# A change to a kernel

A Trainium2 kernel in raw Bass. Each change is traced through the code before it is run; then its result is given, and at the end why.

## The inputs

From the reference program:

~~~python
D_MODEL = 1024
BATCH = 1
SEQ = 512
DEPTH = 2
N_HEADS = 16
HEAD_DIM = D_MODEL // N_HEADS
D_FF = -(-8 * D_MODEL // (3 * 256)) * 256
N_A_LAYERS = DEPTH // 2
N_B_LAYERS = DEPTH - N_A_LAYERS
BLOCK = 128
ROPE_THETA = 10000.0
NORM_EPS = 1e-6
DILATED_BRANCHES = ((128, 1), (512, 4), (2048, 16))
DEPTH_2 = 1
CHUNK = 64
D_SHORT = D_MODEL
D_CONF = D_MODEL
SHORT_K = 3
CONF_K = 31
D_FF_2 = -(-8 * D_MODEL // (3 * 256)) * 256
N_MOD = 6
EPS = 1e-6
LN_EPS = 1e-5
SPLITS = (D_SHORT, 2 * D_SHORT, 3 * D_SHORT,
          3 * D_SHORT + D_CONF, 3 * D_SHORT + 2 * D_CONF,
          3 * D_SHORT + 2 * D_CONF + D_MODEL)
D_IN = 3 * D_SHORT + 2 * D_CONF + 2 * D_MODEL
_drawn_inputs = setup_inputs
def setup_inputs(seed=0):
    out = dict(first_inputs(seed))
    for name, value in second_inputs(seed + 1).items():
        if name != "x":
            out[name + "_2"] = value
    return out
def setup_inputs(seed=0):
    import zlib
    import numpy as np
    out = dict(_drawn_inputs(seed))
    spreads = {}
    factors = {'norm_mix': 3.285,
     'norm_kv': 8.0,
     'norm_ffn': 2.92,
     'norm_final': 2.728,
     'norm_mix_g_2': 3.016,
     'conv_conf_b_2': 27.103,
     'conf_ln_g_2': 51.937,
     'conf_ln_b_2': 183.037,
     'norm_ffn_g_2': 3.701}
    for name, (base, spread) in spreads.items():
        noise = np.random.default_rng([zlib.crc32(name.encode()), seed]).standard_normal(out[name].shape)
        drawn = base * np.exp(spread * noise) if base else spread * noise
        out[name] = __import__('jax').numpy.asarray(drawn.astype(out[name].dtype))
    for name, factor in factors.items():
        out[name] = (out[name] * factor).astype(out[name].dtype)
    return out
~~~

## The kernel

This version passes the check below. Parts that the changes do not touch are left out, as marked.

~~~python
from contextlib import ExitStack
import numpy as np
import concourse.bass as bass
from concourse import mybir
F32 = mybir.dt.float32
F32R = mybir.dt.float32r
BF16 = mybir.dt.bfloat16
ALU = mybir.AluOpType
ACT = mybir.ActivationFunctionType
P = 128
SEQ = 512
D = 1024
KD = D // P
HEADS = 16
HD = 64
PAIRS = HEADS // 2
DFF = 2816
FT = DFF // P
PARTS = (8, 8, 6)
# ... lines 20 to 23 left out
BLK = 128
# ... lines 25 to 27 left out
U_WO = (12, 62)
U_FFN = (16, 66, 140)
U_CONF, U_SHORT, U_GA, U_GB, U_CO, U_OUT = 100, 108, 120, 128, 132, 136
ADA_TILES = PARTS[0] + KD + PARTS[1]
ROWS = 4
assert ADA_TILES * 2 == 48
U_END = U_FFN[2] + (2 * FT + len(PARTS) * KD) // 2
OFF_Q = {0: 0, 1: 128, 2: 384, 3: 768}
TRI = 1280
BANKS = 5
# ... lines 38 to 42 left out
C_ID, C_ONE, C_MASK, C_COS, C_SIN, C_COUNT = 0, 128, 256, 384, 896, 1408
C_ALL = C_COUNT + TRI
V_MIX0, V_MIX1, V_KV, V_FFN0, V_FFN1, V_FIN, V_MIX2, V_CB, V_LG, V_LB, V_FFN2, V_FIN2, V_C, V_ADA = (
    0, 8, 16, 24, 32, 40, 48, 56, 64, 72, 80, 88, 96, 104)
V_SW = V_ADA + 48
V_CW = V_SW + KD * SHORT_K
V_ALL = V_CW + KD * CONF_K
M_SH1, M_SC1, M_G1, M_SH2, M_SC2, M_G2 = 0, 8, 16, 24, 32, 40
# ... lines 51 to 70 left out
def wait(eng, sem, value):
    if isinstance(value, int) and value <= 0:
        return
    eng.wait_ge(sem, value)
# ... lines 75 to 78 left out
def loop(eng, lo, hi, body, peel=False):
# ... lines 80 to 84 left out
def build_program(nc, x_t, const_d, vec_d, stream, ada_w, c_row, out_t):
    with ExitStack() as ctx:
        def sb(name, shape, dt=F32, stack=ctx):
            return stack.enter_context(nc.sbuf_tensor(name, shape, dt))
        def sem(name):
            return ctx.enter_context(nc.semaphore(name))
        h = sb("h", [P, KD, SEQ])
        xh, xl = sb("xh", [P, KD, SEQ], F32R), sb("xl", [P, KD, SEQ], F32R)
        yh, yl = sb("yh", [P, KD, SEQ], F32R), sb("yl", [P, KD, SEQ], F32R)
        raw = [sb(f"raw{s}", [P, KD, P]) for s in range(2)]
        wh = [sb(f"wh{s}", [P, KD, P], F32R) for s in range(2)]
        wl = [sb(f"wl{s}", [P, KD, P], F32R) for s in range(2)]
        con = sb("con", [P, C_ALL])
        vec = sb("vec", [P, V_ALL])
        idb, maskb = sb("idb", [P, P], BF16), sb("maskb", [P, P], BF16)
        rstd = sb("rstd", [P, SEQ])
        ssum = sb("ssum", [P, SEQ])
        sq = [sb(f"sq{s}", [P, SEQ]) for s in range(2)]
        tmp = [sb(f"tmp{s}", [P, SEQ]) for s in range(2)]
        modc = sb("modc", [P, 48])
# ... lines 105 to 108 left out
        gmc = sb("gmc", [P, 16])
        mhalf, phalf = sb("mhalf", [P, 1]), sb("phalf", [P, 1])
        gfe = sb("gfe", [P, KD])
        epsc = sb("epsc", [P, 2])
        with ExitStack() as r:
# ... lines 114 to 119 stand in the diff
            qkv = [sb(f"qkv{i}", [P, SEQ], F32, r) for i in range(3)]
            vn = sb("vn", [P, NB, P], F32, r)
# ... lines 122 to 128 left out
        acc = sb("acc", [P, KD, SEQ])
        csb, sgt = sb("csb", [P, SEQ]), sb("sgt", [P, SEQ])
        cv = sb("cv", [P, PADS + SEQ])
        G = [ctx.enter_context(nc.psum_tensor(f"G{s}", [P, SEQ], F32)) for s in range(2)]
        Z = [ctx.enter_context(nc.psum_tensor(f"Z{s}", [P, SEQ], F32)) for s in range(BANKS)]
        O = ctx.enter_context(nc.psum_tensor("O", [P, SEQ], F32))
        in_vec, in_con = sem("in_vec"), sem("in_con")
        in_h = [sem(f"in_h{n}") for n in range(KD)]
        landed = [sem("landed0"), sem("landed1")]
        w_hi, w_lo = sem("w_hi"), sem("w_lo")
        used = sem("used")
        evac = [sem("evac0"), sem("evac1")]
# ... lines 141 to 143 left out
        sq_ready, sq_added = sem("sq_ready"), sem("sq_added")
        sq2_ready, sq2_added = sem("sq2_ready"), sem("sq2_added")
        stat = sem("stat")
# ... lines 147 to 153 stand in the diff
        gfe_sum, gfe_ready = sem("gfe_sum"), sem("gfe_ready")
# ... lines 155 to 168 left out
        silu, a_raw, a_hi, a_lo = sem("silu"), sem("a_raw"), sem("a_hi"), sem("a_lo")
# ... lines 170 to 179 left out
        mix_t, mix_hi, mix_lo = sem("mix_t"), sem("mix_hi"), sem("mix_lo")
        hg_ready = sem("hg_ready")
        done_d, done_p, stored = sem("done_d"), sem("done_p"), sem("stored")
        passed = sem("passed")
        block = ctx.enter_context(nc.Block())
        def f32(ap):
            return ap.bitcast(F32)
# ... lines 187 to 191 left out
        ones = con[:, C_ONE:C_ONE + P]
# ... lines 193 to 199 stand in the diff
        FIRST_V = Z[3]
        first_sq = [sp[:, c, :] for c in range(BANKS)] + [ez[:, c, :] for c in range(KD - BANKS)]
        @block.sync
        def _(eng):
            def load(u, s):
                wait(eng, w_lo, 2 * (u - 1) + s + 1)
                g = 2 * u + s
                src = stream[g] if isinstance(g, int) else stream[bass.ds(g, 1)].rearrange("a p k c -> (a p) k c")
                eng.dma_start(raw[s][:, :, :], src).then_inc(landed[s], 16)
# ... lines 209 to 220 left out
            for which in range(2):
# ... lines 222 to 238 left out
                u, j = u + KD // 2, j + KD
# ... lines 240 to 270 stand in the diff
                        wait_apart(eng, evac[s], u + 1, passed)
                        if gains is not None:
                            eng.activation(tile(xh, n), tile(h, n), ACT.Copy,
                                           scale=col(vec, gains + n)).then_inc(x_hi, 1)
                        if gains2 is not None:
                            eng.activation(tile(x2h, n), tile(h, n), ACT.Copy,
                                           scale=col(vec, gains2 + n)).then_inc(x2_hi, 1)
                        if fin:
                            wait_apart(eng, sq2_added, n + 1, passed)
# ... lines 280 to 298 stand in the diff
                    p = 2 * i + par
# ... lines 300 to 303 left out
                    def split(j):
# ... lines 305 to 336 left out
                    if layer == 0:
# ... lines 338 to 341 left out
                        split(0)
                        if attn:
# ... lines 344 to 350 stand in the diff
                        if attn:
# ... lines 352 to 383 left out
            def sum_ada(j, s):
                eng.wait_ge(ada_times, j + 1)
                eng.activation(araw[s][:, :], araw[s][:, :], ACT.Copy, accum_out=col(adac, j)).then_inc(ada_sum, 1)
# ... lines 387 to 395 stand in the diff
                            split_hi(v + 1, 1)
                            wait_apart(eng, a_raw, n + f + 1, passed)
                            eng.activation(tile(hid, n), af[:, :], ACT.Copy).then_inc(a_hi, 1)
                        else:
# ... lines 400 to 410 stand in the diff
                                sum_ada(ROWS * w + j + s, s)
                    else:
                        with eng.Fori(0, nt) as n:
                            unit(n)
                    u, f, j = u + nt, f + nt, j + nt
                    if part < len(PARTS) - 1:
                        with eng.Fori(0, KD // ROWS) as w:
                            for s in range(ROWS):
                                split_hi(ROWS // 2 * w + u + s // 2 + 1, s % 2)
                                if which < 2 and part == 0:
                                    sum_ada(ROWS * w + j + s, s)
# ... lines 422 to 440 stand in the diff
            for n in range(KD):
# ... lines 442 to 444 left out
                eng.activation(xh[:, n, :], h[:, n, :], ACT.Copy,
                               scale=vec[:, V_MIX0 + n:V_MIX0 + n + 1]).then_inc(x_hi, 1)
# ... lines 447 to 455 left out
            residual(U_WO[1], Q_FFN1, V_FFN1)
# ... lines 457 to 472 stand in the diff
                    def step(j):
# ... lines 474 to 527 left out
            with eng.Fori(U_CO, U_CO + KD // 2) as u:
                for s in range(2):
                    n = 2 * (u - U_CO) + s
                    split_hi(u + 1, s)
# ... lines 532 to 546 stand in the diff
                if isinstance(u, int) and u >= U_END:
# ... lines 548 to 558 stand in the diff
                        eng.wait_ge(used, 2 * u + s + 1)
                        if gate is None:
                            eng.tensor_tensor(tile(h, n), G[s][:, :], tile(h, n), ALU.add).then_inc(evac[s], 1)
                        else:
                            eng.scalar_tensor_tensor(tile(h, n), G[s][:, :], col(modc, gate + n), tile(h, n),
                                                     ALU.mult, ALU.add).then_inc(evac[s], 1)
                        split_lo(u + 1, s)
                        if gains is not None:
                            eng.wait_ge(evac[s], u + 1)
# ... lines 568 to 577 stand in the diff
                eng.tensor_scalar(var4[:, :], O[:, 0:NB], 1.0 / D, eps, ALU.mult, ALU.add).then_inc(var_ready, 1)
                eng.wait_ge(root_ready, r + 1)
                eng.tensor_tensor(tmp[0][:, :].rearrange("p (b t) -> p b t", b=NB),
                                  ident.unsqueeze(1).to_broadcast([P, NB, P]),
                                  root4[:, :].unsqueeze(2).to_broadcast([P, NB, P]), ALU.mult).then_inc(diag_ready, 1)
# ... lines 583 to 710 left out
            def ffn(which, last):
                u, f = U_FFN[which], FT * which
                for part, nt in enumerate(PARTS):
# ... lines 714 to 734 left out
                    if part < len(PARTS) - 1:
                        residual(u, gate=M_G2 if which == 2 else None)
# ... lines 737 to 752 stand in the diff
                    if i > 0:
# ... lines 754 to 760 stand in the diff
                    total = chain[k % 2][:, :]
# ... lines 762 to 810 left out
            def last_of_first(u):
                eng.wait_ge(ada_sum, 2 * half)
                eng.tensor_tensor(modc[:, half:2 * half], adac[:, half:2 * half], vec[:, V_ADA + half:V_ADA + 2 * half],
                                  ALU.add).then_inc(modc_ready, 1)
                eng.wait_ge(modc_ready, 2)
                for at, scale, gain in ((0, M_SC1, V_MIX2), (KD, M_SC2, V_FFN2)):
                    eng.scalar_tensor_tensor(gmc[:, at:at + KD], modc[:, scale:scale + KD], 1.0, vec[:, gain:gain + KD],
# ... lines 818 to 832 stand in the diff
                    n = 4 * t + m
                    u = U_CONF + n
                    eng.wait_ge(used, 2 * u + 2)
# ... lines 836 to 930 left out
            def mix(u):
                for s in range(2):
# ... lines 933 to 939 left out
                    eng.tensor_tensor(tmp[s][:, :], tmp[s][:, :], tile(ma, n), ALU.add).then_inc(mix_t, 1)
                    eng.wait_ge(mix_hi, n + 1)
# ... lines 942 to 955 stand in the diff
                eng.memset(ssum[:, :], 0.0).then_inc(ss_clear, 1)
                eng.wait_ge(ss_clear, count + 1)
            def add_square(s, count):
                eng.wait_ge(sq_ready, count + 1)
                wait(eng, sq_added, count)
                eng.tensor_tensor(ssum[:, :], ssum[:, :], sq[s][:, :], ALU.add).then_inc(sq_added, 1)
            def add_second(s, n):
                eng.wait_ge(sq2_ready, n + 1)
                eng.wait_ge(sq2_added, n + 2)
                eng.tensor_tensor(ssum2, ssum2, tmp[s][:, :], ALU.add).then_inc(sq2_added, 1)
            def add_round(rnd, second=False, but_last=False):
                with eng.Fori(0, KD // 2 - but_last) as i:
                    for s in range(2):
# ... lines 969 to 988 stand in the diff
                   .then_inc(root_ready, 1)
                clear(cleared)
# ... lines 991 to 1077 left out
            eng.memset(ssum2, 0.0).then_inc(sq2_added, 2)
            inverse_root(S_FFN1, 4)
# ... lines 1080 to 1089 stand in the diff
            split_lo(U_GB + 1, 0)
            inverse_root(S_VAR, 5)
            split_lo(U_GB + 1, 1)
            for u in (U_GB + 2, U_GB + 3, U_CO):
# ... lines 1094 to 1110 stand in the diff
                        if bank is None:
                            wait(eng, evac[s], u)
                    if ready is mod_lo:
# ... lines 1114 to 1124 stand in the diff
                        product(u, s, src_h, src_l, ready, before, kt)
            def both(u, src_h, src_l, ready, before):
                for k in range(KD):
                    for s in range(2):
                        product(u, s, src_h, src_l, ready, before, ks=[k])
            def statistic(ready, count, total=ssum, at=0):
                eng.wait_ge(ready, count)
# ... lines 1132 to 1144 stand in the diff
            def attention(layer):
                base = PAIRS * layer
                x_before = 2 * KD * layer
# ... lines 1148 to 1271 left out
                slot(PAIRS // 2, 0, gemm=False)
# ... lines 1273 to 1279 stand in the diff
                        spread_root(stat_idx)
                        product(u, 1, src_h, src_l, ready, x_before, ks=range(7, KD))
                        steps(u + 1, 1, src_h, src_l, ready, x_before)
                    elif part == 0:
                        both(u, src_h, src_l, ready, x_before)
                        steps(u + 1, nt - 1, src_h, src_l, ready, x_before)
                    if which < 2 and part == 0:
                        steps(u + 2, nt - 2, src_h, src_l, ready, x_before)
# ... lines 1288 to 1294 stand in the diff
                    product(U_WO[layer], s, yh, yl, o_lo, PAIRS * layer, ks=[KD - 1])
# ... lines 1296 to 1298 left out
            ffn(0, xh, xl, yh, yl, KD, S_FFN0, KD * (Q_FFN0 + 1))
# ... lines 1300 to 1336 stand in the diff
def ffn_tiles(gate, up, down):
    g, u, at = tiles(gate), tiles(up), 0
    out = []
    for nt in PARTS:
# ... lines 1341 to 1356 left out
    stream = np.concatenate(
        [turn(qkv_a[0:8], qkv_a[8:16], qkv_a[16:24]), tiles(a["w_o_a"][0])]
        + ffn_tiles(a["w_gate"][0], a["w_up"][0], a["w_down"][0])
        + [turn(tiles(a["w_q_b"][0]), kv[0:8], kv[8:16]), tiles(a["w_o_b"][0])]
        + ffn_tiles(a["w_gate"][1], a["w_up"][1], a["w_down"][1])
        + [turn(gl_c, v_c), turn(c_s, v_s, b_s), turn(g_a, tiles(a["w_short_out_2"][0])), g_b,
# ... lines 1363 to 1383 left out
    args.append(nc.dram_tensor("out_t", [P, KD, SEQ], F32, kind="ExternalOutput").ap())
# ... lines 1385 to 1387 left out
~~~

## The check

Each version is built for the chip and then run in the instruction-level simulator with its race detector on. The run must end, and the outputs must be finite and agree with the reference within bounds. A version can fail by a data race, a semaphore race, a deadlock, NaN or inf, wrong values, a read of memory that it has not written, or a refusal by the build. The simulator fills memory that was never written with NaN and refuses most reads of bytes that still belong to an earlier tile.

## Change 1, to the kernel above

~~~diff
--- before.py
+++ after.py
@@ -114,6 +114,10 @@
             stay = sb("stay", [P, BANKS, SEQ], F32, r)
         with ExitStack() as r:
             ma, sgb = sb("ma", [P, KD, SEQ], F32, r), sb("sgb", [P, KD, SEQ], F32, r)
+        with ExitStack() as r:
+            fraw = [sb(f"fraw{s}", [P, KD, P], F32, r) for s in range(2)]
+            fwh = [sb(f"fwh{s}", [P, KD, P], F32R, r) for s in range(2)]
+            fwl = [sb(f"fwl{s}", [P, KD, P], F32R, r) for s in range(2)]
         x2h, x2l = sb("x2h", [P, KD, SEQ], F32R), sb("x2l", [P, KD, SEQ], F32R)
         with ExitStack() as r:
             qh, ql, kh, kl = [sb(n, [P, SEQ], F32R, r) for n in ("qh", "ql", "kh", "kl")]
@@ -147,7 +151,8 @@
         var_ready, root_ready = sem("var_ready"), sem("root_ready")
         diag_ready, spread = sem("diag_ready"), sem("spread")
         rstd_ready = sem("rstd_ready")
-        wide, wide_rstd, wide_ln, wide_out = sem("wide"), sem("wide_rstd"), sem("wide_ln"), sem("wide_out")
+        wide, wide_rstd, wide_ln = sem("wide"), sem("wide_rstd"), sem("wide_ln")
+        half_used, half_evac, half_sq = sem("half_used"), sem("half_evac"), sem("half_sq")
         mod_t = sem("mod_t")
         mod_hi0, mod_x1, mod_hi1 = sem("mod_hi0"), sem("mod_x1"), sem("mod_hi1")
         mod_lo = [sem("mod_lo0"), sem("mod_lo1")]
@@ -193,7 +198,12 @@
         ssum2 = con[:, C_COUNT:C_COUNT + SEQ]
         Q_IN, Q_FFN0, Q_MID, Q_FFN1, Q_FIN, Q_VAR, Q_FFN2, Q_OUT = range(8)
         S_FFN0, S_MID, S_FFN1, S_MEAN, S_VAR = range(5)
-        W_IN, W_MIX2, W_FIN, W_FFN2, W_OUT = range(5)
+        W_IN, W_MIXA, W_FINA, W_MIXB, W_FINB, W_FFNA, W_FFNB, W_OUTA, W_OUTB = range(9)
+        R_IN, R_MIXA, R_MIXB, R_FIN, R_FFNA, R_FFNB, R_OUTA, R_OUTB = range(8)
+        J_MIX, J_FFN, J_OUT = range(3)
+        HALVES = (slice(0, SEQ // 2), slice(SEQ // 2, SEQ))
+        LATE = (Z[4], Z[3])
+        FIRST = (U_CONF, U_FFN[2])
         POOL_OUT = 3
         LAST_FILL = ({0: 0, 2: 1, 10: 8, 13: 10, 15: 11, 24: 14}, {0: 0, 4: 3, 12: 8, 15: 10, 17: 11, 24: 14})
         WF = Z[3]
@@ -240,31 +250,43 @@
                 with eng.Fori(0, PARTS[1] // ROWS) as w:
                     beside_up(w)
                 at = u + PARTS[1]
+            for u, free, value in ((U_CONF, used, 2 * U_WO[1]), (U_FFN[2], mix_t, KD)):
+                with eng.Fori(at, u) as v:
+                    load(v, 0)
+                    load(v, 1)
+                eng.wait_ge(free, value)
+                for s in range(2):
+                    eng.dma_start(fraw[s][:, :, :], stream[2 * u + s]).then_inc(landed[s], 16)
+                at = u + 1
             with eng.Fori(at, U_END) as v:
                 load(v, 0)
                 load(v, 1)
-            for n in (3, 0, 4, 1, 5, 2, 6, 7):
-                if n < POOL_OUT:
-                    eng.wait_ge(done_p, n + 1)
-                else:
-                    eng.wait_ge(done_d, n - POOL_OUT + 1)
-                eng.dma_start(out_t[:, n, :], h[:, n, :]).then_inc(stored, 16)
-            eng.wait_ge(stored, 16 * KD)
+            for half, cols in enumerate(HALVES):
+                for n in (3, 0, 4, 5, 1, 6, 7, 2):
+                    if n < POOL_OUT:
+                        eng.wait_ge(done_p, POOL_OUT * half + n + 1)
+                    else:
+                        eng.wait_ge(done_d, (KD - POOL_OUT) * half + n - POOL_OUT + 1)
+                    eng.dma_start(out_t[:, n, cols], h[:, n, cols]).then_inc(stored, 16)
+            eng.wait_ge(stored, 2 * 16 * KD)
         @block.scalar
         def _(eng):
-            def split_hi(u, s):
+            def split_hi(u, s, behind=1):
                 if isinstance(u, int) and u >= U_END:
                     return
                 wait(eng, landed[s], 16 * (u + 1))
-                wait(eng, used, 2 * (u - 1) + s + 1)
+                wait(eng, used, 2 * (u - behind) + s + 1)
                 eng.activation(wh[s][:, :, :], raw[s][:, :, :], ACT.Copy).then_inc(w_hi, 1)
+            def split_first(u, s):
+                eng.wait_ge(landed[s], 16 * (u + 1))
+                eng.activation(fwh[s][:, :, :], fraw[s][:, :, :], ACT.Copy).then_inc(w_hi, 1)
             def square(n, s, count, src, ready, value):
                 wait_apart(eng, ready, value, passed)
                 if not isinstance(count, int) or count > 1:
                     wait_apart(eng, sq_added, count - 1, passed)
                 eng.activation(sq[s][:, :], tile(src, n), ACT.Square).then_inc(sq_ready, 1)
-            def residual(u0, rnd, gains=None, gains2=None, fin=False, last=False):
-                def pair(u, store_gain=False):
+            def residual(u0, rnd, gains=None, gains2=None, fin=False, last=False, pairs=KD // 2):
+                def pair(u):
                     for s in range(2):
                         n = 2 * (u - u0) + s
                         split_hi(u + 1, s)
@@ -280,19 +302,33 @@
                             eng.activation(tmp[s][:, :], tile(h, n), ACT.Square,
                                            scale=col(gfe, n)).then_inc(sq2_ready, 1)
                         square(n, s, 8 * rnd + n, h, evac[s], u + 1)
-                        if store_gain:
+                        if last:
                             eng.activation(tile(acc, n), tile(h, n), ACT.Copy,
                                            scale=col(vec, V_FIN2 + n)).then_inc(hg_ready, 1)
-                with eng.Fori(u0, u0 + KD // 2 - last) as u:
-                    pair(u, last)
-                if last:
-                    pair(u0 + KD // 2 - 1)
-            def inverse_root(idx, total, out, eps, between):
+                with eng.Fori(u0, u0 + pairs) as u:
+                    pair(u)
+            def half_square(u, joint, rnd, s, half, second=False):
+                n, cols = KD - 2 + s, HALVES[half]
+                if half:
+                    eng.wait_ge(half_evac, 2 * joint + s + 1)
+                else:
+                    eng.wait_ge(evac[s], u + 1)
+                if second:
+                    eng.wait_ge(sq2_added, n + 1)
+                    eng.activation(tmp[s][:, cols], h[:, n, cols], ACT.Square, scale=gfe[:, n:n + 1]).then_inc(sq2_ready, 1)
+                    return
+                eng.wait_ge(sq_added, KD * rnd + n - 1)
+                sq_op = eng.activation(sq[s][:, cols], h[:, n, cols], ACT.Square)
+                if s and half:
+                    sq_op.then_inc(sq_ready, 2)
+                else:
+                    sq_op.then_inc(half_sq, 1)
+            def inverse_root(idx, rdx, total, out, eps, between, cols=slice(0, SEQ)):
                 eng.wait_ge(wide, idx + 1)
-                eng.activation(between[:, :], total[:, :], ACT.Ln, bias=epsc[:, eps:eps + 1],
+                eng.activation(between[:, cols], total[:, cols], ACT.Ln, bias=epsc[:, eps:eps + 1],
                                scale=1.0 / D).then_inc(wide_ln, 1)
-                eng.wait_ge(wide_ln, idx + 1)
-                eng.activation(out[:, :], between[:, :], ACT.Exp, scale=-0.5).then_inc(wide_rstd, 1)
+                eng.wait_ge(wide_ln, rdx + 1)
+                eng.activation(out[:, cols], between[:, cols], ACT.Exp, scale=-0.5).then_inc(wide_rstd, 1)
             def attention(layer):
                 base = PAIRS * layer
                 def slot(i, par, gemm=True, attn=True):
@@ -344,7 +380,7 @@
                             copy_turned(1, 1)
                         else:
                             eng.wait_ge(gfe_sum, 2)
-                            inverse_root(W_IN, O, rstd, 0, csb)
+                            inverse_root(W_IN, R_IN, O, rstd, 0, csb)
                             eng.preload_act_table_set("sigmoid_and_others")
                         if gemm:
                             copy_hi(qh, 0)
@@ -387,9 +423,10 @@
             def ffn(which, hid, last):
                 u, f = U_FFN[which], FT * which
                 for part, nt in enumerate(PARTS):
-                    def unit(n):
+                    def unit(n, split=True):
                         v = n + u
-                        split_hi(v + 1, 0)
+                        if split:
+                            split_hi(v + 1, 0)
                         if which < 2:
                             eng.wait_ge(evac[0], v + 1)
                             eng.activation(si[:, :], gs[:, :], ACT.Silu).then_inc(silu, 1)
@@ -400,11 +437,16 @@
                             eng.wait_ge(used, 2 * v + 1)
                             eng.wait_ge(evac[1], v)
                             eng.activation(sgt[:, :], G[0][:, :], ACT.Silu).then_inc(evac[0], 1)
-                            split_hi(v + 1, 1)
+                            if split:
+                                split_hi(v + 1, 1)
                             wait_apart(eng, evac[1], v + 1, passed)
                             eng.activation(tile(hid, n), csb[:, :], ACT.Copy).then_inc(a_hi, 1)
                     j = ADA_TILES * which + (PARTS[0] + KD) * part
-                    if which < 2 and part < 2:
+                    if which == 2 and part == 0:
+                        unit(0, False)
+                        with eng.Fori(1, nt) as n:
+                            unit(n)
+                    elif which < 2 and part < 2:
                         with eng.Fori(0, nt // ROWS) as w:
                             for s in range(ROWS):
                                 unit(ROWS * w + s)
@@ -422,19 +464,19 @@
                     else:
                         last(u)
                     u += KD // 2
-            def modulated(rnd, shift, hi):
-                r = KD // 2 * rnd
-                for i in range(KD // 2):
+            def modulated(rnd, half, shift, hi, pairs=range(KD // 2)):
+                r, cols = KD // 2 * (2 * rnd + half), HALVES[half]
+                for i in pairs:
                     n = 2 * i
                     eng.wait_ge(mod_t, 2 * (r + i) + 1)
-                    eng.activation(hi[:, n, :], Z[n % 4][:, :], ACT.Identity,
+                    eng.activation(hi[:, n, cols], Z[n % 4][:, cols], ACT.Identity,
                                    bias=modc[:, shift + n:shift + n + 1]).then_inc(mod_hi0, 1)
                     eng.wait_ge(mod_t, 2 * (r + i) + 2)
                     wait(eng, mod_lo[1], r + i)
-                    eng.activation(tmp[1][:, :], Z[1][:, :], ACT.Identity,
+                    eng.activation(tmp[1][:, cols], Z[1][:, cols], ACT.Identity,
                                    bias=modc[:, shift + n + 1:shift + n + 2]).then_inc(mod_x1, 1)
                     eng.wait_ge(mod_x1, r + i + 1)
-                    eng.activation(hi[:, n + 1, :], tmp[1][:, :], ACT.Copy).then_inc(mod_hi1, 1)
+                    eng.activation(hi[:, n + 1, cols], tmp[1][:, cols], ACT.Copy).then_inc(mod_hi1, 1)
             eng.preload_act_table_set("natural_log_exp_and_others")
             split_hi(0, 0)
             eng.wait_ge(in_vec, 16)
@@ -457,16 +499,34 @@
             def last_of_first(u):
                 eng.preload_act_table_set("natural_log_exp_and_others")
                 eng.wait_ge(gfe_ready, 1)
-                residual(u, Q_FIN, fin=True)
+                residual(u, Q_FIN, fin=True, pairs=KD // 2 - 1)
             ffn(1, yh, last_of_first)
-            inverse_root(W_MIX2, O, O, 1, rstd)
-            inverse_root(W_FIN, WF, WF, 0, csb)
-            modulated(0, M_SH1, xh)
-            with eng.Fori(U_CONF, U_CONF + KD) as u:
-                split_hi(u + 1, 0)
+            for s in range(2):
+                split_first(U_CONF, s)
+            for s in range(2):
+                half_square(U_CONF - 1, J_MIX, Q_FIN, s, 0, second=True)
+            for s in range(2):
+                half_square(U_CONF - 1, J_MIX, Q_FIN, s, 0)
+            half_square(U_CONF - 1, J_MIX, Q_FIN, 0, 1, second=True)
+            half_square(U_CONF - 1, J_MIX, Q_FIN, 0, 1)
+            inverse_root(W_MIXA, R_MIXA, O, rstd, 1, csb, HALVES[0])
+            modulated(0, 0, M_SH1, xh, pairs=(0,))
+            half_square(U_CONF - 1, J_MIX, Q_FIN, 1, 1, second=True)
+            half_square(U_CONF - 1, J_MIX, Q_FIN, 1, 1)
+            modulated(0, 0, M_SH1, xh, pairs=(1, 2, 3))
+            inverse_root(W_MIXB, R_MIXB, O, rstd, 1, csb, HALVES[1])
+            split_hi(U_CONF + 1, 0, behind=2)
+            modulated(0, 1, M_SH1, xh)
+            split_hi(U_CONF + 1, 1, behind=2)
+            inverse_root(W_FINB, R_FIN, Z[4], WF, 0, csb)
+            def gate_conf(u):
                 eng.wait_ge(used, 2 * u + 1)
                 eng.wait_ge(evac[1], u)
                 eng.activation(sgt[:, :], G[0][:, :], ACT.Sigmoid).then_inc(evac[0], 1)
+            gate_conf(U_CONF)
+            with eng.Fori(U_CONF + 1, U_CONF + KD) as u:
+                split_hi(u + 1, 0)
+                gate_conf(u)
                 split_hi(u + 1, 1)
             with eng.Fori(0, KD // 2) as i:
                 for par in range(2):
@@ -532,15 +592,30 @@
                     wait_apart(eng, mix_t, n + 1, passed)
                     eng.activation(tile(xh, n), tmp[s][:, :], ACT.Copy).then_inc(mix_hi, 1)
             eng.preload_act_table_set("natural_log_exp_and_others")
-            residual(U_OUT, Q_FFN2)
-            inverse_root(W_FFN2, O, O, 0, rstd)
-            modulated(1, M_SH2, yh)
+            residual(U_OUT, Q_FFN2, pairs=KD // 2 - 1)
+            for s in range(2):
+                split_first(U_FFN[2], s)
+            for s in range(2):
+                half_square(U_FFN[2] - 1, J_FFN, Q_FFN2, s, 0)
+            half_square(U_FFN[2] - 1, J_FFN, Q_FFN2, 0, 1)
+            inverse_root(W_FFNA, R_FFNA, O, rstd, 0, csb, HALVES[0])
+            modulated(1, 0, M_SH2, yh, pairs=(0,))
+            half_square(U_FFN[2] - 1, J_FFN, Q_FFN2, 1, 1)
+            modulated(1, 0, M_SH2, yh, pairs=(1, 2, 3))
+            inverse_root(W_FFNB, R_FFNB, O, rstd, 0, csb, HALVES[1])
+            split_hi(U_FFN[2] + 1, 0, behind=2)
+            modulated(1, 1, M_SH2, yh)
+            split_hi(U_FFN[2] + 1, 1, behind=2)
             def last_of_second(u):
                 eng.preload_act_table_set("natural_log_exp_and_others")
-                residual(u, Q_OUT, last=True)
+                residual(u, Q_OUT, last=True, pairs=KD // 2 - 1)
             ffn(2, xh, last_of_second)
-            inverse_root(W_OUT, O, O, 0, rstd)
-            eng.activation(tmp[0][:, :], rstd[:, :], ACT.Exp, scale=-0.5).then_inc(wide_out, 1)
+            for s in range(2):
+                half_square(U_END - 1, J_OUT, Q_OUT, s, 0)
+            half_square(U_END - 1, J_OUT, Q_OUT, 0, 1)
+            inverse_root(W_OUTA, R_OUTA, O, tmp[0], 0, rstd, HALVES[0])
+            half_square(U_END - 1, J_OUT, Q_OUT, 1, 1)
+            inverse_root(W_OUTB, R_OUTB, O, tmp[0], 0, rstd, HALVES[1])
         @block.vector
         def _(eng):
             def split_lo(u, s):
@@ -548,11 +623,31 @@
                     return
                 eng.wait_ge(w_hi, 2 * u + s + 1)
                 eng.tensor_tensor(wl[s][:, :, :], raw[s][:, :, :], f32(wh[s][:, :, :]), ALU.subtract).then_inc(w_lo, 1)
+            def split_first(u, s):
+                eng.wait_ge(w_hi, 2 * u + s + 1)
+                eng.wait_ge(w_lo, 2 * u + s)
+                eng.tensor_tensor(fwl[s][:, :, :], fraw[s][:, :, :], f32(fwh[s][:, :, :]), ALU.subtract).then_inc(w_lo, 1)
+            def half_residual(u, joint, s, half, gate=None):
+                n, cols = KD - 2 + s, HALVES[half]
+                if half:
+                    eng.wait_ge(used, 2 * u + s + 1)
+                else:
+                    eng.wait_ge(half_used, 2 * joint + s + 1)
+                total = (LATE if half else G)[s][:, HALVES[0]]
+                if gate is None:
+                    new = eng.tensor_tensor(h[:, n, cols], total, h[:, n, cols], ALU.add)
+                else:
+                    new = eng.scalar_tensor_tensor(h[:, n, cols], total, modc[:, gate + n:gate + n + 1], h[:, n, cols],
+                                                   ALU.mult, ALU.add)
+                if half:
+                    new.then_inc(half_evac, 1)
+                else:
+                    new.then_inc(evac[s], 1)
             def operand_lo(hi, lo, n, gain, hi_sem, lo_sem, count):
                 eng.wait_ge(hi_sem, count + 1)
                 eng.scalar_tensor_tensor(tile(lo, n), tile(h, n), gain, f32(tile(hi, n)), ALU.mult,
                                          ALU.subtract).then_inc(lo_sem, 1)
-            def residual(u0, gate=None, x_before=None, x2_before=None, gains=None, gains2=None, last=False):
+            def residual(u0, gate=None, x_before=None, x2_before=None, gains=None, gains2=None, pairs=KD // 2):
                 def pair(u):
                     for s in range(2):
                         n = 2 * (u - u0) + s
@@ -568,10 +663,8 @@
                             operand_lo(xh, xl, n, col(vec, gains + n), x_hi, x_lo, x_before + n)
                         if gains2 is not None:
                             operand_lo(x2h, x2l, n, col(vec, gains2 + n), x2_hi, x2_lo, x2_before + n)
-                with eng.Fori(u0, u0 + KD // 2 - last) as u:
+                with eng.Fori(u0, u0 + pairs) as u:
                     pair(u)
-                if last:
-                    pair(u0 + KD // 2 - 1)
             def statistic(idx, eps, between=None):
                 r = idx - (idx > S_MEAN)
                 eng.wait_ge(stat, idx + 1)
@@ -737,16 +830,16 @@
                     else:
                         last(u)
                     u += KD // 2
-            def modulated(rnd, gm, shift, hi, lo):
-                r = KD // 2 * rnd
+            def modulated(rnd, half, gm, shift, hi, lo, between=None):
+                r, cols = KD // 2 * (2 * rnd + half), HALVES[half]
                 def scaled(bank, n):
-                    eng.scalar_tensor_tensor(bank[:, :], h[:, n, :], gmc[:, gm + n:gm + n + 1], O[:, :], ALU.mult,
-                                             ALU.mult).then_inc(mod_t, 1)
+                    eng.scalar_tensor_tensor(bank[:, cols], h[:, n, cols], gmc[:, gm + n:gm + n + 1], rstd[:, cols],
+                                             ALU.mult, ALU.mult).then_inc(mod_t, 1)
                 def even_lo(i):
                     n = 2 * i
                     eng.wait_ge(mod_hi0, r + i + 1)
-                    eng.scalar_tensor_tensor(lo[:, n, :], Z[n % 4][:, :], modc[:, shift + n:shift + n + 1],
-                                             f32(hi[:, n, :]), ALU.add, ALU.subtract).then_inc(mod_lo[0], 1)
+                    eng.scalar_tensor_tensor(lo[:, n, cols], Z[n % 4][:, cols], modc[:, shift + n:shift + n + 1],
+                                             f32(hi[:, n, cols]), ALU.add, ALU.subtract).then_inc(mod_lo[0], 1)
                 for i in range(KD // 2):
                     wait(eng, mod_lo[0], r + i - 1)
                     scaled(Z[2 * i % 4], 2 * i)
@@ -754,7 +847,18 @@
                         even_lo(i - 1)
                     wait(eng, mod_x1, r + i)
                     scaled(Z[1], 2 * i + 1)
+                    if i == 0 and between is not None:
+                        half_residual(*between)
                 even_lo(KD // 2 - 1)
+            def joint(u, j, rnd, root, gate, gm, shift, hi, lo):
+                for s in range(2):
+                    split_first(u + 1, s)
+                for s in range(2):
+                    half_residual(u, j, s, 0, gate)
+                half_residual(u, j, 0, 1, gate)
+                for half in range(2):
+                    eng.wait_ge(wide_rstd, root + half + 1)
+                    modulated(rnd, half, gm, shift, hi, lo, between=None if half else (u, j, 1, 1, gate))
             chain = Z
             def taps(t, part, parts):
                 for k in range(-(-CONF_K * part // parts), -(-CONF_K * (part + 1) // parts)):
@@ -818,15 +922,14 @@
                                              ALU.add, ALU.mult).then_inc(gmc_ready, 1)
                 eng.wait_ge(gmc_ready, 1)
                 eng.tensor_tensor(gmc[:, 0:KD], gmc[:, 0:KD], vec[:, V_FIN:V_FIN + KD], ALU.mult).then_inc(gmc_ready, 1)
-                residual(u)
+                residual(u, pairs=KD // 2 - 1)
             ffn(1, last_of_first)
             def output(n):
                 eng.scalar_tensor_tensor(tile(h, n), tile(h, n), col(vec, V_FIN + n), WF[:, :],
                                          ALU.mult, ALU.mult).then_inc(y_ready, 1)
             eng.wait_ge(gmc_ready, 3)
-            eng.wait_ge(wide_rstd, W_MIX2 + 1)
-            modulated(0, 0, M_SH1, xh, xl)
-            eng.wait_ge(wide_rstd, W_FIN + 1)
+            joint(U_CONF - 1, J_MIX, 0, R_MIXA, None, 0, M_SH1, xh, xl)
+            eng.wait_ge(wide_rstd, R_FIN + 1)
             eng.wait_ge(padded, 2)
             def conf(t):
                 for m in range(4):
@@ -942,14 +1045,19 @@
                     eng.tensor_tensor(tile(xl, n), tmp[s][:, :], f32(tile(xh, n)), ALU.subtract).then_inc(mix_lo, 1)
             loop(eng, U_CO, U_CO + KD // 2, mix, peel=True)
             eng.wait_ge(y_ready, KD)
-            residual(U_OUT, gate=M_G1)
-            eng.wait_ge(wide_rstd, W_FFN2 + 1)
-            modulated(1, KD, M_SH2, yh, yl)
-            ffn(2, lambda u: residual(u, gate=M_G2, last=True))
-            eng.wait_ge(wide_rstd, W_OUT + 1)
-            for n in range(POOL_OUT, KD):
-                eng.scalar_tensor_tensor(h[:, n, :], h[:, n, :], vec[:, V_FIN2 + n:V_FIN2 + n + 1], O[:, :],
-                                         ALU.mult, ALU.mult).then_inc(done_d, 1)
+            residual(U_OUT, gate=M_G1, pairs=KD // 2 - 1)
+            joint(U_FFN[2] - 1, J_FFN, 1, R_FFNA, M_G1, KD, M_SH2, yh, yl)
+            ffn(2, lambda u: residual(u, gate=M_G2, pairs=KD // 2 - 1))
+            for s in range(2):
+                half_residual(U_END - 1, J_OUT, s, 0, M_G2)
+            half_residual(U_END - 1, J_OUT, 0, 1, M_G2)
+            for half, cols in enumerate(HALVES):
+                eng.wait_ge(wide_rstd, R_OUTA + half + 1)
+                for n in range(POOL_OUT, KD):
+                    if half == 0 and n == POOL_OUT + 1:
+                        half_residual(U_END - 1, J_OUT, 1, 1, M_G2)
+                    eng.scalar_tensor_tensor(h[:, n, cols], h[:, n, cols], vec[:, V_FIN2 + n:V_FIN2 + n + 1],
+                                             tmp[0][:, cols], ALU.mult, ALU.mult).then_inc(done_d, 1)
         @block.gpsimd
         def _(eng):
             def clear(count):
@@ -969,20 +1077,18 @@
                         if second:
                             add_second(s, 2 * i + s)
                         add_square(s, 2 * i + s + 8 * rnd)
-                if but_last:
-                    if second:
-                        add_second(0, KD - 2)
-                    add_square(0, KD - 2 + 8 * rnd)
             def clear_after(idx, rnd):
                 eng.wait_ge(wide, idx + 1)
-                eng.wait_ge(sq_added, 8 * rnd + KD - 1)
-                eng.memset(ssum[:, :], 0.0).then_inc(sq_added, 1)
+                eng.wait_ge(sq_added, 8 * rnd + KD - 2)
+                eng.memset(ssum[:, :], 0.0).then_inc(sq_added, 2)
             def modulated(rnd, hi, lo):
-                r = KD // 2 * rnd
-                for i in range(KD // 2):
-                    n = 2 * i + 1
-                    eng.wait_ge(mod_hi1, r + i + 1)
-                    eng.tensor_tensor(lo[:, n, :], tmp[1][:, :], f32(hi[:, n, :]), ALU.subtract).then_inc(mod_lo[1], 1)
+                for half, cols in enumerate(HALVES):
+                    r = KD // 2 * (2 * rnd + half)
+                    for i in range(KD // 2):
+                        n = 2 * i + 1
+                        eng.wait_ge(mod_hi1, r + i + 1)
+                        eng.tensor_tensor(lo[:, n, cols], tmp[1][:, cols], f32(hi[:, n, cols]), ALU.subtract)\
+                           .then_inc(mod_lo[1], 1)
             def inverse_root(idx, cleared):
                 eng.wait_ge(var_ready, idx + 1)
                 eng.tensor_tensor(root4[:, :], var4[:, :], mhalf[:, 0:1].to_broadcast([P, NB]), ALU.pow)\
@@ -1080,10 +1186,10 @@
             eng.wait_ge(gfe_sum, 5)
             eng.tensor_tensor(gfe[:, :], gfe[:, :], phalf[:, 0:1].to_broadcast([P, KD]), ALU.pow).then_inc(gfe_ready, 1)
             ffn(1, yh, yl, Q_FIN)
-            clear_after(W_FIN, Q_FIN)
+            modulated(0, xh, xl)
+            clear_after(W_FINB, Q_FIN)
             eng.memset(cin[:, :, 0:PADC], 0.0).then_inc(padded, 1)
             eng.memset(cv[:, 0:PADS], 0.0).then_inc(padded, 1)
-            modulated(0, xh, xl)
             with eng.Fori(U_CONF + 1, U_GB + 1) as u:
                 for s in range(2):
                     split_lo(u, s)
@@ -1094,17 +1200,21 @@
                 for s in range(2):
                     split_lo(u, s)
             add_round(Q_FFN2, but_last=True)
-            clear_after(W_FFN2, Q_FFN2)
             modulated(1, yh, yl)
+            clear_after(W_FFNB, Q_FFN2)
             ffn(2, xh, xl, Q_OUT)
-            for n in range(POOL_OUT):
-                eng.wait_ge(hg_ready, n + 1)
-                eng.wait_ge(wide_out, 1)
-                eng.tensor_tensor(h[:, n, :], acc[:, n, :], tmp[0][:, :], ALU.mult).then_inc(done_p, 1)
+            for half, cols in enumerate(HALVES):
+                for n in range(POOL_OUT):
+                    eng.wait_ge(hg_ready, n + 1)
+                    eng.wait_ge(wide_rstd, R_OUTA + half + 1)
+                    eng.tensor_tensor(h[:, n, cols], acc[:, n, cols], tmp[0][:, cols], ALU.mult).then_inc(done_p, 1)
         @block.tensor
         def _(eng):
-            def product(u, s, src_h, src_l, ready, before, kt=KD, ks=None, bank=None):
-                total = G[s] if bank is None else bank
+            def product(u, s, src_h, src_l, ready, before, kt=KD, ks=None, bank=None, half=None, at=None, first=False,
+                        done=used):
+                cols = slice(0, SEQ) if half is None else HALVES[half]
+                total = (G[s] if bank is None else bank)[:, cols if at is None else HALVES[at]]
+                hi, lo = (fwh[s], fwl[s]) if first else (wh[s], wl[s])
                 for k in (range(kt) if ks is None else ks):
                     if k == 0:
                         eng.wait_ge(w_lo, 2 * u + s + 1)
@@ -1114,11 +1224,11 @@
                         eng.wait_ge(ready[k % 2], before // 2 + k // 2 + 1)
                     else:
                         eng.wait_ge(ready, before + k + 1)
-                    eng.matmul(total[:, :], wh[s][:, k, :], src_h[:, k, :], start=k == 0, stop=False)
-                    eng.matmul(total[:, :], wh[s][:, k, :], src_l[:, k, :], start=False, stop=False)
-                    mm = eng.matmul(total[:, :], wl[s][:, k, :], src_h[:, k, :], start=False, stop=k == kt - 1)
-                    if k == kt - 1:
-                        mm.then_inc(used, 1)
+                    eng.matmul(total, hi[:, k, :], src_h[:, k, cols], start=k == 0, stop=False)
+                    eng.matmul(total, hi[:, k, :], src_l[:, k, cols], start=False, stop=False)
+                    mm = eng.matmul(total, lo[:, k, :], src_h[:, k, cols], start=False, stop=k == kt - 1)
+                    if k == kt - 1 and done is not None:
+                        mm.then_inc(done, 1)
             def steps(u0, pairs, src_h, src_l, ready, before, kt=KD):
                 with eng.Fori(u0, u0 + pairs) as u:
                     for s in range(2):
@@ -1132,13 +1242,35 @@
                 for b in range(NB):
                     mm = eng.matmul(O[:, at + b:at + b + 1], total[:, BLK * b:BLK * b + BLK], ones[:, 0:1], start=True, stop=True)
                 mm.then_inc(stat, 1)
-            def wide_sum(out, first, count, total, last, ready, value, start=True, finish=True):
-                if start:
-                    eng.wait_ge(first, count)
-                    eng.matmul(out[:, :], ones, total, start=True, stop=False)
-                if finish:
-                    eng.wait_ge(ready, value)
-                    eng.matmul(out[:, :], ones, last[:, :], start=False, stop=True).then_inc(wide, 1)
+            def wide_half(out, half, added, count, total, parts, ready):
+                cols = HALVES[half]
+                eng.wait_ge(added, count)
+                eng.matmul(out[:, cols], ones, total[:, cols], start=True, stop=False)
+                for s in range(2):
+                    eng.wait_ge(*ready[s])
+                    mm = eng.matmul(out[:, cols], ones, parts[s][:, cols], start=False, stop=s == 1)
+                mm.then_inc(wide, 1)
+            def wide_square(out, half, joint, rnd):
+                ready = [(half_sq, 3 * joint + 2 * half + s + 1) for s in range(2)]
+                if half:
+                    ready[1] = (sq_ready, KD * (rnd + 1))
+                wide_half(out, half, sq_added, KD * rnd + KD - 2, ssum, sq, ready)
+            def wide_second(out, half):
+                wide_half(out, half, sq2_added, KD, ssum2, tmp, [(sq2_ready, KD - 2 + 2 * half + s + 1) for s in range(2)])
+            def joint(u, src_h, src_l, ready, before, kt, first_sum):
+                for s in range(2):
+                    product(u, s, src_h, src_l, ready, before, kt, half=0, done=half_used)
+                product(u, 0, src_h, src_l, ready, before, kt, bank=LATE[0], half=1, at=0)
+                first_sum()
+                product(u, 1, src_h, src_l, ready, before, kt, bank=LATE[1], half=1, at=0)
+            def first_unit(u, src_h, src_l, before, sums):
+                for half in range(2):
+                    for k in range(KD):
+                        for s in range(2):
+                            product(u, s, src_h, src_l, mod_lo, before + KD * half, ks=[k], half=half, first=True,
+                                    done=used if half else None)
+                        if half == 0 and k in sums:
+                            sums[k]()
             def spread_root(idx):
                 eng.wait_ge(diag_ready, idx - (idx > S_MEAN) + 1)
                 eng.matmul(O[:, :], ones, tmp[0][:, :], start=True, stop=True).then_inc(spread, 1)
@@ -1273,7 +1405,9 @@
             def ffn(which, src_h, src_l, hid_h, hid_l, x_before, stat_idx=None, count=None, ready=x_lo):
                 u, f = U_FFN[which], FT * which
                 for part, nt in enumerate(PARTS):
-                    if part == 0 and stat_idx is not None:
+                    if part == 0 and which == 2:
+                        steps(u + 1, nt - 1, src_h, src_l, ready, x_before)
+                    elif part == 0 and stat_idx is not None:
                         product(u, 0, src_h, src_l, ready, x_before)
                         statistic(sq_added, count)
                         product(u, 1, src_h, src_l, ready, x_before, ks=range(0, 7))
@@ -1288,7 +1422,7 @@
                     elif part > 0:
                         steps(u, nt, src_h, src_l, ready, x_before)
                     u += nt
-                    steps(u, KD // 2, hid_h, hid_l, a_lo, f, nt)
+                    steps(u, KD // 2 - (which > 0 and part == 2), hid_h, hid_l, a_lo, f, nt)
                     u, f = u + KD // 2, f + nt
             def output(layer):
                 for s in range(2):
@@ -1300,37 +1434,36 @@
             attention(1)
             output(1)
             ffn(1, xh, xl, yh, yl, 3 * KD, S_FFN1, KD * (Q_FFN1 + 1))
-            mix2 = (O, sq2_added, KD + 1, ssum2, tmp[1], sq2_ready, KD)
-            fin = (WF, sq_added, KD * Q_FIN + KD - 1, ssum[:, :], sq[1], sq_ready, KD * (Q_FIN + 1))
-            wide_sum(*mix2, finish=False)
-            wide_sum(*fin, finish=False)
-            wide_sum(*mix2, start=False)
-            wide_sum(*fin, start=False)
-            both(U_CONF, xh, xl, mod_lo, 0)
-            steps(U_CONF + 1, 7 + 12, xh, xl, mod_lo, 0)
+            joint(U_CONF - 1, yh, yl, a_lo, 2 * FT - PARTS[2], PARTS[2], lambda: wide_second(O, 0))
+            eng.wait_ge(half_evac, 2 * J_MIX + 1)
+            wide_square(Z[4], 0, J_MIX, Q_FIN)
+            first_unit(U_CONF, xh, xl, 0, {2: lambda: wide_second(O, 1), 5: lambda: wide_square(Z[4], 1, J_MIX, Q_FIN)})
+            steps(U_CONF + 1, 7 + 12, xh, xl, mod_lo, KD)
             with eng.Fori(U_GA, U_GA + KD - 1) as u:
-                product(u, 0, xh, xl, mod_lo, 0)
+                product(u, 0, xh, xl, mod_lo, KD)
                 product(u, 1, yh, yl, s_lo, 0)
             u = U_GA + KD - 1
-            product(u, 0, xh, xl, mod_lo, 0)
+            product(u, 0, xh, xl, mod_lo, KD)
             product(u, 1, yh, yl, s_lo, 0, ks=range(0, 2))
             eng.wait_ge(tap_d, NV_OPS * KD)
             eng.matmul(O[:, :], ones, ssum[:, :], start=True, stop=True).then_inc(stat, 1)
             product(u, 1, yh, yl, s_lo, 0, ks=range(2, KD))
-            product(U_GB, 0, xh, xl, mod_lo, 0)
-            product(U_GB, 1, xh, xl, mod_lo, 0)
+            product(U_GB, 0, xh, xl, mod_lo, KD)
+            product(U_GB, 1, xh, xl, mod_lo, KD)
             statistic(sq_added, KD * (Q_VAR + 1))
             u = U_GB + 1
-            product(u, 0, xh, xl, mod_lo, 0, ks=range(0, 5))
+            product(u, 0, xh, xl, mod_lo, KD, ks=range(0, 5))
             spread_root(S_VAR)
-            product(u, 0, xh, xl, mod_lo, 0, ks=range(5, KD))
-            product(u, 1, xh, xl, mod_lo, 0)
-            steps(u + 1, 2, xh, xl, mod_lo, 0)
+            product(u, 0, xh, xl, mod_lo, KD, ks=range(5, KD))
+            product(u, 1, xh, xl, mod_lo, KD)
+            steps(u + 1, 2, xh, xl, mod_lo, KD)
             steps(U_CO, 4, yh, yl, u_lo, 0)
-            steps(U_OUT, 4, xh, xl, mix_lo, 0)
-            wide_sum(O, sq_added, KD * Q_FFN2 + KD - 1, ssum[:, :], sq[1], sq_ready, KD * (Q_FFN2 + 1))
-            ffn(2, yh, yl, xh, xl, KD, ready=mod_lo)
-            wide_sum(O, sq_added, KD * Q_OUT + KD - 1, ssum[:, :], sq[1], sq_ready, KD * (Q_OUT + 1))
+            steps(U_OUT, 3, xh, xl, mix_lo, 0)
+            joint(U_FFN[2] - 1, xh, xl, mix_lo, 0, KD, lambda: wide_square(O, 0, J_FFN, Q_FFN2))
+            first_unit(U_FFN[2], yh, yl, 2 * KD, {3: lambda: wide_square(O, 1, J_FFN, Q_FFN2)})
+            ffn(2, yh, yl, xh, xl, 3 * KD, ready=mod_lo)
+            joint(U_END - 1, xh, xl, a_lo, 3 * FT - PARTS[2], PARTS[2], lambda: wide_square(O, 0, J_OUT, Q_OUT))
+            wide_square(O, 1, J_OUT, Q_OUT)
 def tiles(w):
     k, n = w.shape
     return w.reshape(k // P, P, n // P, P).transpose(2, 1, 0, 3)
~~~

### Trace

1. Hunks in order.
   - SBUF: `fraw`, `fwh`, `fwl` (8 KiB each per partition) are added in a released stack in front of `x2h`/`x2l`.
   - Semaphores: `wide_out` goes; `half_used`, `half_evac`, `half_sq` come.
   - Constants: `W_*`, `R_*`, `J_*`, `HALVES`, `LATE = (Z[4], Z[3])`.
   - Sync: units 100 and 140 are loaded into `fraw`, and the outputs leave in halves.
   - Scalar: `split_first`, `half_square`, `inverse_root` by columns, `modulated` by half, `behind=2`.
   - Vector: `split_first`, `half_residual`, `joint`, `modulated` through `rstd` instead of `O`.
   - GpSimd: `clear_after` adds 2, `modulated` by half, final products by half.
   - Tensor: `product` gets half, at, first and done; `wide_half`, `joint`, `first_unit` are new; `mod_lo` bases change.

2. Aliasing. The 24 KiB of `fraw`, `fwh` and `fwl` start where `x2h` starts, and end within the 32 KiB of `x2h` plus `x2l`. `ma`/`sgb` share that start. The DMA of unit 100 waits for `used` 2*62 = 124, so every product before `U_WO[1]` is over, including those that read x2. For unit 140, `mix_t` KD = 8 is incremented by the add that reads `ma`. The `sgb` read feeds `tmp[s]` in front of it (lines left out). Later writers of `ma` follow units after 100. Nothing printed overlaps live bytes. No space growth follows, since x2 already covers the range.

3. Weight counters at unit 100. Scalar's residual over 96..98 splits up to unit 99. `split_first(100, s)` raises `w_hi` to 201 and 202. Vector waits for these and for `w_lo` 200 and 201, then gives 201 and 202. `load(101, 0)` waits for `w_lo` 201. `split_hi(101, 0, behind=2)` waits for `used` 2*99+1 = 199, which covers the last reader of `wh[0]`, since unit 100 reads `fwh`. GpSimd's `split_lo` starts at `U_CONF + 1` = 101. At FFN 2, `unit(0, False)` skips splits already made for 141. The counts agree and no cycle appears.

4. The `joint` banks. Half 0 of unit 99 goes to `G[0]`, `G[1]` with `half_used`; half 1 goes to `Z[4]`, `Z[3]` with `used`. `half_residual` reads columns 0..255 of `LATE`, where `at=0` put them. `wide_square(Z[4], 0, ...)` comes after `half_evac` 1, the read of `Z[4]`. `Z[3]` becomes `WF` only in `inverse_root(W_FINB, ...)`, after `modulated(0, 1)`, whose `mod_t` increments follow Vector's read of `Z[3]`. At J_FFN, Tensor's writes to `Z[3]` depend on weights that Vector split after `eng.wait_ge(y_ready, KD)`. These close.

5. Could Tensor write `O` half 1 while Scalar reads half 0 in the same bank? `wide_second(O, 1)` runs after k = 2, so `mod_lo` is already up, and that needed `wide_rstd` 2, which follows the Ln read of `O`. In the FFN joint the sum runs after k = 3 and is covered likewise. In J_OUT, `wide_square(O, 1)` waits for `sq_ready` 64, which comes from Scalar's last square, issued behind both activations of OUTA; Exp waited for `wide_ln` 8, so the Ln read is complete. Ordered.

6. Half sums. `half_sq` for joint 0 reaches 1, 2, 3, and the last square adds 2 to `sq_ready`: 6 + 2 = 8 per round. `wide_square` asks for 1, 2, then 3 and KD*(rnd+1). `sq2_ready` reaches 7, 8, 9, 10, as asked. `sq_added` in the rounds Q_FIN and Q_FFN2 is 6 adds plus a memset of 2 = 8. `sq2_added` is 2 + 6 = 8 = KD. The Tensor order second A, square A, second B, square B equals W_MIXA, FINA, MIXB, FINB = 1..4. All agree.

7. `modulated`. Round 0 uses r = 0 and 4, round 1 uses 8 and 12. Tensor's bases 0, 8, 16, 24 are halved in `ready[k % 2]`, giving 0, 4, 8, 12. `first_unit` restarts `start` on `G[s]` for half 1 only after half 0 is complete; the cleared bits of half 0 do no harm, because first_mm clears bits and not data. `tmp[1]` half 1 is overwritten only after MIXB, hence after `wide_second(O, 1)` read it.

8. DMA semaphores. Normal loads carry `wait(eng, w_lo, 2 * (u - 1) + s + 1)`. A load of u thus starts only after unit u-1 has landed, been split high and split low, and each `landed[s]` has one DMA in flight. What orders the new DMA of unit 100 behind `load(99, s)`? Sync runs `load(99, 0)`, `load(99, 1)`, `eng.wait_ge(used, 124)`, then `eng.dma_start(fraw[s]..., stream[200 + s]).then_inc(landed[s], 16)`. `load(99, 0)` began after `w_lo` 197, when `used` was far above 124. That wait therefore holds nothing back.

9. In numbers: `landed[0]` is 1584 after units 0..98. `load(99, 0)` brings 16 and the `fraw[0]` DMA 16 more, both in flight. Scalar's `split_hi(99, 0)` waits for 16 * 100 = 1600. Either DMA's increments, or a mixture, can bring 1584 to 1600. The destinations differ, so bytes do not collide, yet the wait no longer proves that `raw[0]` holds unit 99.

10. Could one queue save it? The Trainium skill's DMA page says completion is not FIFO per issuing engine, and that two in-flight DMAs sharing one semaphore let a wait pass before the first has landed. The strongly ordered increment is per SDMA engine only, so one of the 16 may run ahead. No wait on `landed[s]` or on `w_lo` 2*99+s+1 stands between the two.

11. The same happens at unit 140. `load(139, s)` waits for `w_lo` of 138, and the next wait is `mix_t` 8. Scalar's split of 138 occurs in the residual over U_OUT = 136, after the mix, so `mix_t` is already 8 when `load(139, s)` is issued. `landed[s]` 16 * 140 = 2240 has two possible sources again.

12. Stores: `stored` is waited on only at its full 256, so sharing is harmless there. `done_p` reaches 3 then 6, `done_d` 5 then 10, as sync asks.

13. Weighing: bank, sum and weight counts close. The remaining fault is the removed one-in-flight rule on `landed[s]`: the wait for 1600 can be met by increments of the unit 100 DMA. The overlap is structural. A race on bytes of `raw[s]` would be its consequence, so the semaphore race should be reported first. The doubt is whether the detector treats DMAs of one queue as ordered; the separate `in_h` semaphore per tile suggests it does not. The forecast is a semaphore race.

Verdict before the run: it fails with a semaphore race (chance of passing: 30 in 100).

### Result

The version failed with a semaphore race.

~~~text
SemaphoreRace: SP (I-799) increments semaphore 110:landed0 from 1600 to 1616 and is not ordered after Activation (I-12912)'s wait for it >= 1600, which can be met by SP (I-785) (incremented it to 1600) and also by this update: on hardware the wait may pass after either.
~~~

## Trying a fix

Steps 8 and 9 hold this fault. Activation's wait for `landed0` >= 1600 is `split_hi(99, 0)`; SP I-785 is `load(99, 0)`, and SP I-799, which goes to 1616, is the `fraw[0]` DMA of unit 100. The repair must order that DMA after load 99's full count; `landed[1]` and unit 140 (step 11) need the same.

~~~diff
--- before.py
+++ after.py
@@ -257,4 +257,5 @@
                 eng.wait_ge(free, value)
                 for s in range(2):
+                    eng.wait_ge(landed[s], 16 * u)
                     eng.dma_start(fraw[s][:, :, :], stream[2 * u + s]).then_inc(landed[s], 16)
                 at = u + 1
~~~

Units 0 to 99 give `landed[s]` 16 * 100 = 1600, and units 0 to 139 give 2240, so the new wait needs every earlier load and nothing else. The `fraw` increment then follows the increments that Activation's wait counted, which is safe even if Activation has not yet waited. The awaited load is already issued, so no cycle arises. The weight is on a second fault in the halves or in the left-out lines that the first race hid. Chance of passing: 70 in 100.

The patched version failed with a data race.

~~~text
PsumBankConflict: PSUM bank conflict (core 0): Activation READ(O) and the earlier PE WRITE(O) both use PSUM bank 7, partitions 0-31, and nothing orders them: the earlier instruction is PE instruction #9428 and engine Activation is only synchronized with PE instructions through #9409. Two engines may not access one 2048-byte PSUM bank within the same 32-partition quadrant at the same time, reads included and whether or not their bytes overlap (here partitions 0-127 on PE and 0-127 on Activation): the bank is one single-ported RAM per partition and the hardware does not arbitrate. On trn2 the NEFF runs to completion and NRT reports TRAINIUM_NC_ERROR_TYPE_PSUM_COLLISION (NRT_EXEC_COMPLETED_WITH_ERR, code 1004), a colliding read can return corrupted data and a colliding Activation or DVE write is mostly dropped; measured for every pairing of a PE write, an Activation read or write and a DVE read or write in one block, clean across quadrants and across banks. Order the two with a semaphore wait, or put them on different banks. (neuron-cc's scheduler fences such pairs, in a pass concourse 
~~~

### A second try, on top of the first

The first fault is gone, and one that it hid shows. Step 5 takes `wide_square(O, 1, J_OUT, Q_OUT)` as held by `sq_ready`, but `wide_half` issues its first matmul after `sq_added` alone, already met for half 0. The numbers fit: PE #9409 ends the half 0 sum, unit 143's second late product is 6 * 3 = 18 matmuls, and #9428 is that first matmul. Activation's Ln of `W_OUTA` waits for `wide` 8, #9409's increment, so its read of O has no order against #9428; the halves share one bank. PE has to wait for that Ln, whose `wide_ln` increment is `R_OUTA + 1` = 7, not 8. The half 1 sums into O at J_MIX and J_FFN follow products with `mod_lo` k = 2 and 3, hence `wide_rstd` and the Ln.

~~~diff
--- before.py
+++ after.py
@@ -1465,4 +1465,5 @@
             ffn(2, yh, yl, xh, xl, 3 * KD, ready=mod_lo)
             joint(U_END - 1, xh, xl, a_lo, 3 * FT - PARTS[2], PARTS[2], lambda: wide_square(O, 0, J_OUT, Q_OUT))
+            eng.wait_ge(wide_ln, R_OUTA + 1)
             wide_square(O, 1, J_OUT, Q_OUT)
 def tiles(w):
~~~

`wide_ln` reaches 7 when the Ln of half 0 completes, so no read of O is left when half 1 is written. That Ln waits for `wide` 8, and the square in front of it for `half_evac` 5, which follows `used` 347; PE raises `used` 347 and `wide` 8 before the new wait, so no cycle arises. The increment to 8 belongs to OUTB's Ln, which needs `wide` 9 from behind the wait, so it is ordered. The failing pair lies in the last joint, which suggests that the earlier ones were already run; wrong values or a fault in the final scaling remain possible. Chance of passing: 86 in 100.

The patched version passed the check.

The pass confirms that both orders suffice for the check; the patched version was not run on a chip. The second run tested the `landed[s]` wait alone and got past the first message. The waits cure both faults. They give up the overlap of the `fraw[s]` DMA with the load before it, which a semaphore of its own would keep, and that of the first half 1 matmul with the Ln. Try 2's "unit 143's second late product" is false: `U_END - 1` is 173; the 18 stands. No other place to mend shows.

## Why change 1 failed

The deciding rule is on the Trainium skill's DMA page: two DMAs in flight sharing one semaphore let a wait pass before the first has landed. In the passing kernel `load`'s `wait(eng, w_lo, 2 * (u - 1) + s + 1)` held each DMA back; the new DMAs bypassed it. An increment that a `>=` wait did not count is safe once it is ordered after that wait, or after the increments that the wait counted. A chip could be harmed: the page records stale data on trn2 from this arithmetic.

For `O` the rule is that PE and Activation may not use one PSUM bank in one quadrant at the same time, whichever columns they touch. Before the change `wide_sum` put one sum into `O` in that last round, and Activation read it after `wide`; no second sum followed. On a chip the collision ends in status 1004 and can corrupt the read.

The trace in hindsight. The forecast was right, by the true cause. Steps 8 to 10 decided it, and the result settles the doubt for the increments of these two DMAs of one queue: the checker does not take them as ordered.

Step 5 is false in "Ordered" for J_OUT, and so is its "`wide_ln` 8": `R_OUTA` + 1 is 7. The run after the first try failed there, and the patched version adds `eng.wait_ge(wide_ln, R_OUTA + 1)`.

Step 13's "bank, sum and weight counts close" is false for that bank. Its "The remaining fault is the removed one-in-flight rule" is false too: there were two. Step 2 leaned partly on left-out lines.

To carry over. When a new DMA increments a semaphore that an existing load stream uses, check that something still orders it after the previous transfer has landed. When a helper issues a PSUM write before its later waits, judge the order by the waits in front of its first matmul.
